# Sums of squares of the dilated q and k taken out of the PSUM eviction into scheduled ScalarE steps of their own

A Trainium2 kernel in raw Bass, reviewed for correctness before it was run.

## The reference

~~~python
import math
import jax, jax.numpy as jnp
from jax import lax
import numpy as np
D_MODEL = 1024
BATCH = 1
SEQ = 256
DEPTH = 2
RMS_EPS = 1e-6
ROPE_THETA = 10000.0
ATTN_Q_BLOCK = 128
MLA_HEADS = 4
MLA_NOPE_DIM = 128
MLA_ROPE_DIM = 64
MLA_V_DIM = 128
MLA_QK_DIM = MLA_NOPE_DIM + MLA_ROPE_DIM
MLA_Q_RANK = 384
MLA_KV_RANK = 256
MLA_WIDTH = MLA_HEADS * MLA_V_DIM
DN_HEADS = 4
DN_HEAD_DIM = 128
DN_WIDTH = DN_HEADS * DN_HEAD_DIM
DN_CONV = 4
DN_CHUNK = 64
DIL_WINDOWS = (128, 512, 2048)
DIL_DILATIONS = (1, 4, 16)
DIL_GROUPS = 3
DIL_HEADS_PER_GROUP = 4
DIL_HEAD_DIM = 128
DIL_QKV_WIDTH = DIL_GROUPS * DIL_HEADS_PER_GROUP * DIL_HEAD_DIM
DIL_WIDTH = DIL_HEADS_PER_GROUP * DIL_HEAD_DIM
DIL_BLOCK = 128
N_BRANCHES = 3
BRANCH_WIDTH = 512
IN_SPLITS = (MLA_Q_RANK, MLA_KV_RANK + MLA_ROPE_DIM, MLA_WIDTH,
             3 * DN_WIDTH, DN_HEADS, DN_HEADS, DN_WIDTH,
             3 * DIL_QKV_WIDTH, DIL_WIDTH,
             N_BRANCHES * D_MODEL)
IN_WIDTH = (MLA_Q_RANK + MLA_KV_RANK + MLA_ROPE_DIM + MLA_WIDTH
            + 3 * DN_WIDTH + 2 * DN_HEADS + DN_WIDTH
            + 3 * DIL_QKV_WIDTH + DIL_WIDTH + N_BRANCHES * D_MODEL)
kernel_name = "hybrid_mla_gdn_dilated_gated_merge"
def rms_norm(x, g):
    xf = x.astype(jnp.float32)
    y = xf * lax.rsqrt(jnp.mean(xf * xf, axis=-1, keepdims=True) + RMS_EPS)
    return (y * g.astype(jnp.float32)).astype(x.dtype)
def l2_normalize(x):
    return x * lax.rsqrt(jnp.sum(x * x, axis=-1, keepdims=True) + 1e-6)
def rope_tables(positions, dim):
    inv_freq = 1.0 / (ROPE_THETA ** (jnp.arange(0, dim, 2, dtype=jnp.float32) / dim))
    ang = positions.astype(jnp.float32)[..., None] * inv_freq
    return jnp.cos(ang), jnp.sin(ang)
def apply_rope(x, cos, sin):
    half = x.shape[-1] // 2
    xf = x.astype(jnp.float32)
    x1, x2 = xf[..., :half], xf[..., half:]
    c, s = cos[:, :, None, :], sin[:, :, None, :]
    return jnp.concatenate([x1 * c - x2 * s, x2 * c + x1 * s], axis=-1).astype(x.dtype)
def split_last(t, sizes):
    cuts, acc = [], 0
    for size in sizes[:-1]:
        acc += size
        cuts.append(acc)
    return jnp.split(t, cuts, axis=-1)
def causal_depthwise_conv(x, w):
    k = w.shape[0]
    return lax.conv_general_dilated(
        x, w[:, None, :].astype(x.dtype), window_strides=(1,), padding=[(k - 1, 0)],
        dimension_numbers=('NWC', 'WIO', 'NWC'), feature_group_count=x.shape[-1])
def causal_block_attention(q, k, v, scale):
    B, S, H, dk = q.shape
    dv = v.shape[-1]
    nb = S // ATTN_Q_BLOCK
    q_blocks = jnp.moveaxis(q.reshape(B, nb, ATTN_Q_BLOCK, H, dk), 1, 0)
    k_pos = jnp.arange(S)
    def one_block(args):
        q_blk, blk = args
        s = jnp.einsum('bqhd,bkhd->bhqk', q_blk, k, preferred_element_type=jnp.float32) * scale
        q_pos = blk * ATTN_Q_BLOCK + jnp.arange(ATTN_Q_BLOCK)
        s = jnp.where(k_pos[None, :] <= q_pos[:, None], s, -jnp.inf)
        p = jax.nn.softmax(s, axis=-1)
        return jnp.einsum('bhqk,bkhd->bqhd', p.astype(v.dtype), v)
    o = lax.map(one_block, (q_blocks, jnp.arange(nb)))
    return jnp.moveaxis(o, 0, 1).reshape(B, S, H, dv)
def mla_branch(q_lat, kv_lat, cos, sin, q_a_norm_g, w_q_b, kv_a_norm_g, w_kv_b, q_norm_g, k_norm_g):
    B, S, _ = q_lat.shape
    q = jnp.einsum('bsr,re->bse', rms_norm(q_lat, q_a_norm_g), w_q_b).reshape(B, S, MLA_HEADS, MLA_QK_DIM)
    c_kv, k_pe = kv_lat[..., :MLA_KV_RANK], kv_lat[..., MLA_KV_RANK:]
    kv = jnp.einsum('bsr,re->bse', rms_norm(c_kv, kv_a_norm_g), w_kv_b).reshape(B, S, MLA_HEADS, MLA_NOPE_DIM + MLA_V_DIM)
    k_nope, v = kv[..., :MLA_NOPE_DIM], kv[..., MLA_NOPE_DIM:]
    q_nope = rms_norm(q[..., :MLA_NOPE_DIM], q_norm_g[:MLA_NOPE_DIM])
    q_pe = apply_rope(rms_norm(q[..., MLA_NOPE_DIM:], q_norm_g[MLA_NOPE_DIM:]), cos, sin)
    k_nope = rms_norm(k_nope, k_norm_g[:MLA_NOPE_DIM])
    k_pe = apply_rope(rms_norm(k_pe, k_norm_g[MLA_NOPE_DIM:])[:, :, None, :], cos, sin)
    q_full = jnp.concatenate([q_nope, q_pe], axis=-1)
    k_full = jnp.concatenate([k_nope, jnp.broadcast_to(k_pe, (B, S, MLA_HEADS, MLA_ROPE_DIM))], axis=-1)
    o = causal_block_attention(q_full, k_full, v, MLA_QK_DIM ** -0.5)
    return o.reshape(B, S, MLA_WIDTH)
def chunk_gated_delta_rule(q, k, v, g, beta):
    B, S, H, dk = q.shape
    dv = v.shape[-1]
    C = DN_CHUNK
    N = S // C
    def chunks(t):
        t = jnp.moveaxis(t, 2, 1)
        return t.reshape(B, H, N, C, *t.shape[3:])
    q, k, v, g, beta = (chunks(t) for t in (q, k, v, g, beta))
    gc = jnp.cumsum(g, axis=-1)
    idx = jnp.arange(C)
    incl = idx[:, None] >= idx[None, :]
    strict = idx[:, None] > idx[None, :]
    decay = jnp.exp(jnp.where(incl, gc[..., :, None] - gc[..., None, :], -jnp.inf))
    k_beta = k * beta[..., None]
    lower = jnp.where(strict, jnp.einsum('bhncd,bhnmd->bhncm', k_beta, k) * decay, 0.0)
    rhs = jnp.concatenate([v * beta[..., None], k_beta * jnp.exp(gc)[..., None]], axis=-1)
    sol = lax.linalg.triangular_solve(lower + jnp.eye(C, dtype=lower.dtype), rhs, left_side=True, lower=True)
    u, w = sol[..., :dv], sol[..., dv:]
    qk = jnp.einsum('bhncd,bhnmd->bhncm', q, k) * decay
    def step(state, inp):
        q_i, k_i, u_i, w_i, gc_i, qk_i = inp
        v_new = u_i - jnp.einsum('bhcd,bhde->bhce', w_i, state)
        o_i = (jnp.einsum('bhcd,bhde->bhce', q_i * jnp.exp(gc_i)[..., None], state)
               + jnp.einsum('bhcm,bhme->bhce', qk_i, v_new))
        g_last = gc_i[..., -1:]
        state = (state * jnp.exp(g_last)[..., None]
                 + jnp.einsum('bhcd,bhce->bhde', k_i * jnp.exp(g_last - gc_i)[..., None], v_new))
        return state, o_i
    xs = tuple(jnp.moveaxis(t, 2, 0) for t in (q, k, u, w, gc, qk))
    state0 = jnp.zeros((B, H, dk, dv), jnp.float32)
    _, o = lax.scan(step, state0, xs)
    o = jnp.moveaxis(o, 0, 2).reshape(B, H, S, dv)
    return jnp.moveaxis(o, 1, 2)
def gated_deltanet_branch(qkv, a, b, conv_w, a_log, dt_bias, out_norm_g):
    B, S, _ = qkv.shape
    mixed = jax.nn.silu(causal_depthwise_conv(qkv, conv_w)).astype(jnp.float32)
    q, k, v = jnp.split(mixed, 3, axis=-1)
    q = l2_normalize(q.reshape(B, S, DN_HEADS, DN_HEAD_DIM)) * (DN_HEAD_DIM ** -0.5)
    k = l2_normalize(k.reshape(B, S, DN_HEADS, DN_HEAD_DIM))
    v = v.reshape(B, S, DN_HEADS, DN_HEAD_DIM)
    beta = jax.nn.sigmoid(b.astype(jnp.float32))
    g = -jnp.exp(a_log.astype(jnp.float32)) * jax.nn.softplus(a.astype(jnp.float32) + dt_bias.astype(jnp.float32))
    o = chunk_gated_delta_rule(q, k, v, g, beta)
    return rms_norm(o, out_norm_g).astype(qkv.dtype).reshape(B, S, DN_WIDTH)
def dilated_window_attention(q, k, v, window, dilation):
    B, S, H, hd = q.shape
    reach = window // dilation
    L = S // dilation
    nb = -(-L // DIL_BLOCK)
    Lp = nb * DIL_BLOCK
    def to_blocks(t):
        t = jnp.swapaxes(t.reshape(B, L, dilation, H, hd), 1, 2)
        t = jnp.pad(t, ((0, 0), (0, 0), (0, Lp - L), (0, 0), (0, 0)))
        return t.reshape(B, dilation, nb, DIL_BLOCK, H, hd)
    def with_previous(t):
        prev = jnp.pad(t[:, :, :-1], ((0, 0), (0, 0), (1, 0), (0, 0), (0, 0), (0, 0)))
        return jnp.concatenate([prev, t], axis=3)
    qb = to_blocks(q)
    kb = with_previous(to_blocks(k))
    vb = with_previous(to_blocks(v))
    s = jnp.einsum('bgnqhd,bgnkhd->bgnhqk', qb, kb, preferred_element_type=jnp.float32) * (hd ** -0.5)
    qi = jnp.arange(DIL_BLOCK)[:, None]
    kc = jnp.arange(2 * DIL_BLOCK)[None, :]
    dist = DIL_BLOCK + qi - kc
    band = (dist >= 0) & (dist <= reach)
    has_prev = (jnp.arange(nb) > 0)[:, None, None] | (kc >= DIL_BLOCK)[None]
    valid = band[None] & has_prev
    s = jnp.where(valid[:, None], s, -jnp.inf)
    m = jnp.max(s, axis=-1, keepdims=True)
    e = jnp.exp(s - m)
    den = jnp.sum(e, axis=-1)
    o = jnp.einsum('bgnhqk,bgnkhd->bgnqhd', e, vb.astype(jnp.float32)) / jnp.swapaxes(den, -1, -2)[..., None]
    lse = jnp.swapaxes(m[..., 0] + jnp.log(den), -1, -2)
    def from_blocks(t):
        t = t.reshape(B, dilation, Lp, *t.shape[4:])[:, :, :L]
        return jnp.swapaxes(t, 1, 2).reshape(B, S, *t.shape[3:])
    return from_blocks(o), from_blocks(lse)
def dilated_branch(qkv, cos, sin, q_norm_g, k_norm_g):
    B, S, _ = qkv.shape
    n_heads = DIL_GROUPS * DIL_HEADS_PER_GROUP
    q, k, v = (t.reshape(B, S, n_heads, DIL_HEAD_DIM) for t in jnp.split(qkv, 3, axis=-1))
    q = apply_rope(rms_norm(q, q_norm_g), cos, sin)
    k = apply_rope(rms_norm(k, k_norm_g), cos, sin)
    grp = (B, S, DIL_GROUPS, DIL_HEADS_PER_GROUP, DIL_HEAD_DIM)
    q, k, v = q.reshape(grp), k.reshape(grp), v.reshape(grp)
    outs, lses = [], []
    for gi in range(DIL_GROUPS):
        o_g, lse_g = dilated_window_attention(q[:, :, gi], k[:, :, gi], v[:, :, gi], DIL_WINDOWS[gi], DIL_DILATIONS[gi])
        outs.append(o_g)
        lses.append(lse_g)
    wts = jax.nn.softmax(jnp.stack(lses, axis=0), axis=0)
    o = jnp.sum(wts[..., None] * jnp.stack(outs, axis=0), axis=0)
    return o.reshape(B, S, DIL_WIDTH).astype(qkv.dtype)
def hybrid_layer(x, cos_r, sin_r, cos_h, sin_h, norm_g, w_in, mla_q_a_norm_g, mla_w_q_b,
                 mla_kv_a_norm_g, mla_w_kv_b, mla_q_norm_g, mla_k_norm_g, dn_conv_w, dn_a_log,
                 dn_dt_bias, dn_out_norm_g, dil_q_norm_g, dil_k_norm_g, w_branch, w_out):
    B, S, _ = x.shape
    h = rms_norm(x, norm_g)
    proj = jnp.einsum('bsd,de->bse', h, w_in)
    (q_lat, kv_lat, z_a, dn_qkv, dn_a, dn_b, z_b, dil_qkv, z_c, gate_logits) = split_last(proj, IN_SPLITS)
    y_a = mla_branch(q_lat, kv_lat, cos_r, sin_r, mla_q_a_norm_g, mla_w_q_b, mla_kv_a_norm_g,
                     mla_w_kv_b, mla_q_norm_g, mla_k_norm_g)
    y_b = gated_deltanet_branch(dn_qkv, dn_a, dn_b, dn_conv_w, dn_a_log, dn_dt_bias, dn_out_norm_g)
    y_c = dilated_branch(dil_qkv, cos_h, sin_h, dil_q_norm_g, dil_k_norm_g)
    ys = jnp.stack([y_a * jax.nn.silu(z_a), y_b * jax.nn.silu(z_b), y_c * jax.nn.silu(z_c)], axis=2)
    branch_out = jnp.einsum('bsnc,ncd->bsnd', ys, w_branch)
    gates = jax.nn.sigmoid(gate_logits.reshape(B, S, N_BRANCHES, D_MODEL))
    mixed = jnp.sum(gates * branch_out, axis=2)
    return x + jnp.einsum('bsd,de->bse', mixed, w_out)
def setup_inputs(seed: int = 0) -> dict:
    key = jax.random.key(seed)
    ks = jax.random.split(key, 24)
    f32 = jnp.float32
    def normal(k, shape, fan_in):
        return jax.random.normal(k, shape, f32) * (fan_in ** -0.5)
    def gain(k, shape):
        return 1.0 + 0.02 * jax.random.normal(k, shape, f32)
    x = jax.random.normal(ks[0], (BATCH, SEQ, D_MODEL), f32)
    offsets = jax.random.randint(ks[1], (BATCH, 1), 0, 1024, dtype=jnp.int32)
    positions = jnp.arange(SEQ, dtype=jnp.int32)[None, :] + offsets
    dt = jnp.exp(jax.random.uniform(ks[14], (DEPTH, DN_HEADS), f32, math.log(1e-3), math.log(1e-1)))
    return {
        "x": x,
        "positions": positions,
        "norm_g": gain(ks[2], (DEPTH, D_MODEL)),
        "w_in": normal(ks[3], (DEPTH, D_MODEL, IN_WIDTH), D_MODEL),
        "mla_q_a_norm_g": gain(ks[4], (DEPTH, MLA_Q_RANK)),
        "mla_w_q_b": normal(ks[5], (DEPTH, MLA_Q_RANK, MLA_HEADS * MLA_QK_DIM), MLA_Q_RANK),
        "mla_kv_a_norm_g": gain(ks[6], (DEPTH, MLA_KV_RANK)),
        "mla_w_kv_b": normal(ks[7], (DEPTH, MLA_KV_RANK, MLA_HEADS * (MLA_NOPE_DIM + MLA_V_DIM)), MLA_KV_RANK),
        "mla_q_norm_g": gain(ks[8], (DEPTH, MLA_QK_DIM)),
        "mla_k_norm_g": gain(ks[9], (DEPTH, MLA_QK_DIM)),
        "dn_conv_w": normal(ks[10], (DEPTH, DN_CONV, 3 * DN_WIDTH), DN_CONV),
        "dn_a_log": jnp.log(jax.random.uniform(ks[11], (DEPTH, DN_HEADS), f32, 1.0, 16.0)),
        "dn_dt_bias": dt + jnp.log(-jnp.expm1(-dt)),
        "dn_out_norm_g": gain(ks[12], (DEPTH, DN_HEAD_DIM)),
        "dil_q_norm_g": gain(ks[13], (DEPTH, DIL_HEAD_DIM)),
        "dil_k_norm_g": gain(ks[15], (DEPTH, DIL_HEAD_DIM)),
        "w_branch": normal(ks[16], (DEPTH, N_BRANCHES, BRANCH_WIDTH, D_MODEL), BRANCH_WIDTH),
        "w_out": normal(ks[17], (DEPTH, D_MODEL, D_MODEL), D_MODEL),
    }
def reference(x, positions, norm_g, w_in, mla_q_a_norm_g, mla_w_q_b, mla_kv_a_norm_g, mla_w_kv_b,
              mla_q_norm_g, mla_k_norm_g, dn_conv_w, dn_a_log, dn_dt_bias, dn_out_norm_g,
              dil_q_norm_g, dil_k_norm_g, w_branch, w_out):
    cos_r, sin_r = rope_tables(positions, MLA_ROPE_DIM)
    cos_h, sin_h = rope_tables(positions, DIL_HEAD_DIM)
    for layer in range(DEPTH):
        x = hybrid_layer(x, cos_r, sin_r, cos_h, sin_h, norm_g[layer], w_in[layer],
                         mla_q_a_norm_g[layer], mla_w_q_b[layer], mla_kv_a_norm_g[layer],
                         mla_w_kv_b[layer], mla_q_norm_g[layer], mla_k_norm_g[layer],
                         dn_conv_w[layer], dn_a_log[layer], dn_dt_bias[layer], dn_out_norm_g[layer],
                         dil_q_norm_g[layer], dil_k_norm_g[layer], w_branch[layer], w_out[layer])
    return x
_drawn_inputs = setup_inputs
def setup_inputs(seed=0):
    import zlib
    import numpy as np
    out = dict(_drawn_inputs(seed))
    spreads = {}
    factors = {'norm_g': 3.564,
     'mla_q_a_norm_g': 8.0,
     'mla_kv_a_norm_g': 8.0,
     'mla_q_norm_g': 8.0,
     'mla_k_norm_g': 8.0,
     'dn_out_norm_g': 6.846,
     'dil_q_norm_g': 8.0,
     'dil_k_norm_g': 8.0}
    for name, (base, spread) in spreads.items():
        noise = np.random.default_rng([zlib.crc32(name.encode()), seed]).standard_normal(out[name].shape)
        drawn = base * np.exp(spread * noise) if base else spread * noise
        out[name] = __import__('jax').numpy.asarray(drawn.astype(out[name].dtype))
    for name, factor in factors.items():
        out[name] = (out[name] * factor).astype(out[name].dtype)
    return out
~~~

## The kernel before

This version passed the check below.

Parts that the change does not touch are left out, as marked.

~~~python
from contextlib import ExitStack
import numpy as np
import concourse.bass as bass
from concourse import mybir
ALU = mybir.AluOpType
ACT = mybir.ActivationFunctionType
AX = mybir.AxisListType
F32 = mybir.dt.float32
F32R = mybir.dt.float32r
I32 = mybir.dt.int32
P = 128
NT = 2
S = NT * P
D = 1024
KC = D // P
H = 4
HD = 128
W = H * HD
CH = 64
DEPTH = 2
EPS = 1e-6
NEG = -1e30
Q_RANK, KV_RANK, ROPE = 384, 256, 64
QK = HD + ROPE
CONV = 4
GROUPS = 3
DILATIONS = (1, 4, 16)
BRANCHES = 3
SUB = 32
GROUPS_OF = 4
EACH = SUB // GROUPS_OF
SOLVE_FIRST, SOLVE_UNITS = 27, 10
PIECES = 2
WARM = 3
SMALL = 600
TABLES_BEHIND = 4, 14
APART = (1, 2)
ROOTS_BEHIND, SUMS_BEHIND = 20, 34
# ... lines 39 to 43 left out
IN_WIDTH = _at
A, B, C = 0, 1, 2
TWO_PI = 2.0 * np.pi
TWO_PI_PARTS = [6.28125]
TWO_PI_PARTS.append(float((np.float32(TWO_PI - 6.28125).view(np.uint32) & np.uint32(0xFFFFE000)).view(np.float32)))
TWO_PI_PARTS.append(float(np.float32(TWO_PI - sum(TWO_PI_PARTS))))
PI_BELOW = float(np.nextafter(np.float32(np.pi), np.float32(0)))
ROUND = 1.5 * 2.0 ** 23
# ... lines 52 to 66 left out
    return us + halves("out", 0, 512) + halves("out", 1, 512)
UNITS = unit_list()
NU = len(UNITS)
PIECES_ALL = DEPTH * NU * PIECES
RAW, SPLIT = 4, 5
ASIDE = 1
def piece_at(layer, u, p):
    return (layer * NU + u) * PIECES + p
def piece(nk, p):
    cut = (nk + 1) // 2
    return (0, cut) if p == 0 else (cut, nk)
def solve_parts():
    rows = list(range(0, SUB - 1, 2))
    cuts = [round(len(rows) * n / SOLVE_UNITS) for n in range(SOLVE_UNITS + 1)]
    return [rows[a:b] for a, b in zip(cuts, cuts[1:])]
def step_table():
    st = {u: [] for u in range(NU)}
    def put(u, *steps):
        st[u] += steps
    put(2, ("ahead",), ("dn_ea",), ("rstd_row",))
    put(3, ("dn_g0",), ("ahead",), ("dn_g1",), ("m_tables",))
    put(4, ("latT", 0), ("latT", 1), ("latT", 2))
    put(5, ("lat_norm",))
    put(6, ("kpe",))
    put(8, ("dn_cv", 0, 0), ("q_sq", 0), ("q_sq", 1), ("dn_cv", 0, 1))
    put(9, ("q_rs",), ("q_rope", 0), ("q_rope", 1), ("tr", "mkp", 0), ("ahead",), ("tr", "mqn", 0))
    put(10, ("tr", "mqn", 1), ("ahead",))
    put(11, ("dn_th", 0), ("dn_silu", 0))
    put(12, ("k_sq", 1), ("k_sq", 0), ("dn_gc",), ("dn_cv", 1, 0), ("k_rs",), ("tr", "mqp", 0), ("ahead",))
    put(13, ("k_norm",))
    put(14, ("dn_bT", 0, 0), ("dn_cv", 1, 1), ("tr", "mkn", 1), ("ahead",), ("dn_bT", 0, 1), ("dn_ss", 0),
        ("tr", "mkn", 0), ("dn_th", 1))
    put(15, ("ahead",), ("sc", "m", 0, 0), ("soft", "m", 0), ("sc", "m", 1, 1), ("sc", "m", 1, 0), ("soft", "m", 1))
    put(16, ("ahead",), ("pT", "m", 0, 0), ("dn_silu", 1))
    put(17, ("dn_cv", 2, 0), ("pT", "m", 1, 0), ("dn_bT", 1, 0), ("pv", "m", 0, 0), ("dn_bT", 1, 1))
    put(18, ("dn_ss", 1), ("pv", "m", 1, 1), ("m_out",), ("ahead",), ("dn_bE", 1, 0))
    put(19, ("d_rs", 0, 0))
    put(21, ("dn_bE", 1, 1), ("d_rope", 0, 0))
    put(22, ("dn_cv", 2, 1), ("tr", "dq", 0), ("dn_row", 0), ("dn_row", 1), ("tr", "dq", 1), ("ahead",), ("dn_kk", 0),
        ("d_rs", 0, 1), ("d_rope", 0, 1), ("d_scale", 0, 1), ("dn_th", 2), ("dn_silu", 2))
    put(23, ("dn_decay",))
    put(24, ("dn_kk", 1), ("dn_bT", 2, 0), ("dn_bT", 2, 1), ("dn_kkE", 0), ("dn_kkE", 1), ("ahead",), ("dn_qk", 0),
        ("tr", "dk", 0), ("tr", "dk", 1), ("dn_Uc",), ("dn_qk", 1), ("sc", 0, 0, 0), ("dn_G",), ("dn_qkE", 1))
    put(25, ("soft", 0, 0), ("dn_H",))
    put(26, ("pT", 0, 0, 0), ("dn_qkE", 0), ("sc", 0, 1, 1), ("d_rs", 1, 0), ("sc", 0, 1, 0), ("soft", 0, 1),
        ("d_rope", 1, 0))
    put(27, ("pT", 0, 1, 0), ("pv", 0, 0, 0))
    put(28, ("pT", 0, 1, 1), ("dn_S", 0), ("d_scale", 1, 0), ("ahead",), ("tr", "dq", 2), ("tr", "dq", 3),
        ("pv", 0, 1, 0), ("d_rs", 1, 1), ("d_rope", 1, 1))
    put(29, ("d_scale", 1, 1), ("ahead",), ("pv", 0, 1, 1))
    put(30, ("dn_S", 1), ("tr", "dk", 3), ("tr", "dk", 2), ("dn_S", 2), ("dn_S", 3), ("ahead",))
    put(31, ("ahead",), ("sc", 1, 0, 0), ("soft", 1, 0), ("sc", 1, 1, 0))
    put(32, ("d_rs", 2, 0), ("dn_S", 4), ("soft", 1, 1), ("ahead",), ("pT", 1, 0, 0), ("d_rope", 2, 0), ("dn_S", 5))
    put(33, ("pT", 1, 1, 0), ("pv", 1, 0, 0))
    put(34, ("d_scale", 2, 0), ("dn_S", 6), ("pv", 1, 1, 0), ("tr", "dq", 4), ("tr", "dq", 5), ("ahead",),
        ("d_rs", 2, 1), ("d_rope", 2, 1), ("dn_S", 7), ("d_scale", 2, 1), ("dn_S", 8), ("dn_S", 9))
    put(36, ("dn_T",), ("tr", "dk", 5), ("tr", "dk", 4), ("sc", 2, 0, 0))
    put(37, ("soft", 2, 0), ("dn_X",))
    put(38, ("sc", 2, 1, 0), ("pT", 2, 0, 0), ("soft", 2, 1), ("ahead",))
    put(39, ("dn_TX",), ("pT", 2, 1, 0), ("d_c0",), ("d_c1",), ("pv", 2, 0, 0), ("d_sum",), ("ahead",), ("d_first",))
    put(40, ("pv", 2, 1, 0), ("dn_X64",))
    put(41, ("d_add",), ("dn_TX64",), ("d_out",))
    put(42, ("dn_w",), ("dn_u", 0), ("ahead",), ("yT", 2, 1))
    put(43, ("yT", 2, 0), ("dn_ds",), ("dn_oc", 0), ("dn_u", 1))
    put(44, ("ahead",))
    put(45, ("dn_oc", 1), ("dn_o", 0), ("ahead",), ("dn_o", 1), ("dn_oss", 1), ("dn_oss", 0))
    put(48, ("dn_on",))
    put(49, ("b_out",), ("ahead",))
    put(50, ("yT", 1, 0), ("yT", 1, 1))
    put(54, ("mT", 0), ("ahead",), ("mT", 1))
    put(56, ("mT", 3))
    return st
def middle_table():
    return {
        18: [("pT", "m", 1, 1), ("pv", "m", 1, 0)],
        19: [("yT", 0, 0), ("d_tables",), ("yT", 0, 1)],
        37: [("dn_wide",)],
        44: [("dn_ws",)],
        56: [("mT", 2)],
    }
def last_part(a, t):
    return 0 if a in APART else t
def scores(a, t):
    return [("sc", a, t, j) for j in range(last_part(a, t) + 1)] + [("soft", a, t)]
def by_parity(u):
    return UNITS[u][:2] in [("dil", 3 * g + 2) for g in APART] + [("z", C)]
def whole(u):
    return UNITS[u][0] in ("qb", "kvb", "branch")
def evict_step(u):
    what, i = UNITS[u][:2]
    return ({"z": "evict_z", "branch": "evict_first" if i // 2 == A else "evict_last" if i == 2 * B + 1 else "evict_branch"}.get(what, "evict"), u)
def build_order():
    steps, middle = step_table(), middle_table()
    order = [(0, ("prep", 0, 0)), (0, ("xT", 0)), (0, ("prep", 0, 1)), (0, ("xT", 1)), (0, ("prep", 1, 0)), (0, ("prep", 1, 1)),
             (0, ("xT", 2)), (0, ("xT", 3)), (0, ("norm",))]
    def ahead(layer, u, p):
        q = piece_at(layer, u, p) + SPLIT - 1
        return [(q // (PIECES * NU), ("prep", q // PIECES % NU, q % PIECES))] if q < PIECES_ALL else []
# ... lines 165 to 181 left out
ORDER = build_order()
UNIT_BANKS = {
# ... lines 184 to 188 left out
STEP_BANK = {
# ... lines 190 to 234 left out
TURN, TURNS = {}, [0] * 8
# ... lines 236 to 239 left out
RAW_AT, RAW_TOTAL = [], [0] * RAW
# ... lines 241 to 243 left out
COUNT, PLACE = {}, {}
# ... lines 245 to 249 left out
ENDS = sum(ends(_u, PIECES - 1) for _u in range(NU))
GATES = [u[1] for u in UNITS if u[0] == "gate" and u[2] == 0]
# ... lines 252 to 257 left out
TAB_COLS = _at
TAB_FIRST, TAB_SECOND = TAB["tri"][0], TAB["not_tri"][0]
# ... lines 260 to 263 left out
GAIN_COLS = _at
ROWS_CONV, ROWS_NORM = CONV * 3 * H, KC
PRM_NORM, PRM_LAT = 0, ROWS_NORM
PRM_CONV = PRM_LAT + Q_RANK // P + KV_RANK // P
PRM_ROWS = PRM_CONV + ROWS_CONV
# ... lines 269 to 292 left out
def hybrid_trunk(nc, x, positions, norm_g, w_in, mla_q_a_norm_g, mla_w_q_b, mla_kv_a_norm_g, mla_w_kv_b,
                 mla_q_norm_g, mla_k_norm_g, dn_conv_w, dn_a_log, dn_dt_bias, dn_out_norm_g,
                 dil_q_norm_g, dil_k_norm_g, w_branch, w_out, tables, out):
    with ExitStack() as ctx:
        def sb(name, cols, dt=F32, rows=P):
            return ctx.enter_context(nc.sbuf_tensor(name, [rows, cols], dt))
        def sem(name):
            return ctx.enter_context(nc.semaphore(name))
# ... lines 301 to 364 left out
        PT = v3(atb(1024), 2)
# ... lines 366 to 419 left out
        def gains(name):
            a, n = GAIN[name]
            return gain[:, a:a + n]
        def d_slot(i):
            return 2 if i % 3 == 1 else i // 3 % 2
        ident = const("ident")
# ... lines 426 to 433 left out
        ps = [ctx.enter_context(nc.psum_tensor(f"bank{b}", [P, 512], F32)) for b in range(8)]
# ... lines 435 to 445 left out
        OPEN = 1
# ... lines 447 to 560 left out
        def _(pe):
# ... lines 562 to 624 left out
            def hd(buf, t, h):
                return buf[:, t, h * P:(h + 1) * P]
            def xT(step, layer):
                if layer > 0:
                    pe.wait_ge(*out_taken(step[1] // 2, layer - 1))
                else:
                    pe.wait_ge(start[f"x_loaded{step[1] // 2}"], 16)
                four(step, layer, square(xs, step[1]))
            def mT(step, layer):
                if step[1] % 2 == 0:
                    pe.wait_ge(*after("vector" if step[1] else "gpsimd", evict_step(unit_of("branch", 2 * B + step[1] // 2)), layer))
                four(step, layer, square(mixed, step[1]))
            def yT_step(step, layer):
                _, n, jp = step
                pe.wait_ge(*after("vector", {A: ("m_out",), B: ("b_out",), C: ("d_out",)}[n], layer))
                four(step, layer, square(z, jp))
            def latT(step, layer):
                j = step[1]
                pe.wait_ge(*block_taken(unit_of("latq", 0), layer))
                pe.wait_ge(*free(step, layer))
                b = banks(step)[0]
# ... lines 646 to 649 left out
            def tr_step(step, layer):
# ... lines 651 to 671 left out
                four(step, layer, lambda o, h: tr(o, src(h), ident))
            def sc(step, layer):
                _, a, t, j = step
                nk = (t + 1) * P
# ... lines 676 to 690 left out
                last.then_inc(bank_full[b], 1)
            def pT(step, layer):
                _, a, t, j = step
                pe.wait_ge(*after("scalar", ("soft", a, t), layer))
                def one(o, n):
                    h, k = (n, 0) if t == 0 or a in APART else (2 * j + n // 2, n % 2)
                    return tr(o, Sc[t][:, h, k * P:(k + 1) * P], ident)
                four(step, layer, one)
            def pv(step, layer):
                _, a, t, j = step
                pe.wait_ge(*taken(("pT", a, t, j), layer))
                pe.wait_ge(*block_taken(unit_of("kvb", 1) if a == "m" else unit_of("dil", 3 * a + 2), layer))
                if j == 0:
                    pe.wait_ge(*free(step, layer))
# ... lines 705 to 730 left out
            def rstd_row(step, layer):
                pe.wait_ge(*after("gpsimd", ("norm",), layer))
                pe.wait_ge(*free(step, layer))
                b = banks(step)[0]
# ... lines 735 to 737 left out
            def dn_bT(step, layer):
                _, i, t = step
                pe.wait_ge(*after("vector", ("dn_silu", i), layer))
                four(step, layer, lambda o, h: tr(o, feat[i][:, h, t * P:(t + 1) * P], ident))
            def feature_tile(buf, t, h):
                return buf[:, h, t * P:(t + 1) * P]
            def dn_kk(step, layer):
                t = step[1]
                pe.wait_ge(*after("vector", ("dn_silu", 1), layer))
                four(step, layer, lambda o, h: mm(o, feature_tile(kT, t, h), feature_tile(kT, t, h), start=True, stop=True))
            def dn_qk(step, layer):
                t = step[1]
                pe.wait_ge(*after("vector", ("dn_silu", 1), layer))
                four(step, layer, lambda o, h: mm(o, feature_tile(kT, t, h), feature_tile(qT, t, h), start=True, stop=True))
            def across(b, product):
# ... lines 753 to 836 left out
        def _(act):
            av = nc.scalar.activation
            def own_next(ins, layer):
                seen["scalar"] += 1
                ins.then_inc(own["scalar"], 1)
                act.wait_ge(own["scalar"], seen["scalar"])
            def prep(step, layer):
                _, u, p = step
                what, i, hf, nk, n = UNITS[u]
# ... lines 846 to 850 left out
                if q >= SPLIT:
                    act.wait_ge(*used(q - SPLIT))
                av(view(w_hi, q % SPLIT, k1 - k0, n), view(raw, q % RAW, k1 - k0, n), ACT.Copy).then_inc(hi_done, 1)
            def evict(step, layer):
                u = step[1]
# ... lines 856 to 858 left out
                if what == "latkv":
                    act.wait_ge(*after("gpsimd", ("norm",), layer))
                elif what in ("qb", "kvb") and i == 0:
                    act.wait_ge(*after("gpsimd", ("lat_norm",), layer))
                    if what == "kvb":
                        act.wait_ge(*after("scalar", ("q_sq", 1), layer))
                elif what == "dil" and i % 3 < 2:
                    if i == 0:
                        act.wait_ge(*full(("tr", "mkp", 0), layer))
                    else:
                        act.wait_ge(*after("vector", ("d_rope", (i - 1) // 3, 0) if i % 3 == 1 else ("d_rope", i // 3 - 1, 1), layer))
                elif what == "z" and i != A:
                    for j in range(2):
                        act.wait_ge(*full(("yT", {C: A, B: C}[i], j), layer))
                elif what == "gate":
                    if i == GATES[0]:
                        act.wait_ge(*full(("tr", "mqp", 0), layer))
                    else:
                        b = unit_of("branch", GATES[GATES.index(i) - 1])
                        act.wait_ge(*(block_taken(b, layer) if UNITS[b][1] // 2 == A else after("gpsimd", evict_step(b), layer)))
                    if i == GATES[1]:
                        act.wait_ge(*full(("tr", "dk", 2 * GROUPS - 1), layer))
                if by_parity(u):
                    act.wait_ge(*roots_there(layer))
                for t in range(NT):
                    if what == "dil" and i % 3 == 2 and t == 0:
                        if i > 2:
                            act.wait_ge(*full(("pv", i // 3 - 1, 1, 0), layer))
                        else:
                            act.wait_ge(*full(("pv", "m", 1, 0), layer))
                            act.wait_ge(*after("vector", ("m_out",), layer))
                    act.wait_ge(*full(bank_unit(u, t), layer))
                    b = unit_bank(u, t)
                    o = ps[b][:, 0:n]
                    if what == "latq":
                        av(ab[:, t, :], o[:, 0:2 * H], ACT.Copy, scale=rstd[:, t:t + 1])
                        dst, o, func, scale = lat[:, t, 0:Q_RANK], o[:, 2 * H:n], ACT.Copy, rstd[:, t:t + 1]
                    elif what == "latkv":
                        dst, func, scale = lat[:, t, Q_RANK:], ACT.Copy, rstd[:, t:t + 1]
                    elif what == "qb":
                        dst, func, scale = mq[:, t, i * n:(i + 1) * n], ACT.Copy, lrs[:, t, 0:1]
                    elif what == "kvb":
                        dst, func, scale = kv[:, t, i * n:(i + 1) * n], ACT.Copy, lrs[:, t, 1:2]
                    elif what == "dil":
                        dst, func, scale = (stg if i % 3 < 2 else dv)[:, t, :], ACT.Copy, (rstd_par if by_parity(u) else rstd)[:, t:t + 1]
                    elif what == "z":
                        dst, func, scale = z[:, t, :], ACT.Tanh, (hrstd_par if by_parity(u) else hrstd)[:, t:t + 1]
                    elif what == "gate":
                        dst, func, scale = gate[:, t, :], ACT.Tanh, hrstd[:, t:t + 1]
                    if what == "dil" and i % 3 < 2:
                        if t == 0 and i > 2:
                            act.wait_ge(*after("gpsimd", ("d_rs", i // 3 - 1, i % 3), layer))
                    ins = av(dst, o, func, scale=scale)
                    ins.then_inc(z_tanh[t] if what == "z" else bank_free[b], 1)
                    if what == "dil" and i % 3 < 2:
                        act.wait_ge(*block_taken(u, layer, t))
                        for h in range(H):
                            c = slice(h * HD, (h + 1) * HD)
                            ins = av(squares[:, c], dst[:, c], ACT.Square, accum_out=d_part[d_slot(i)][:, t, h:h + 1])
                        ins.then_inc(squares_done, 1)
            def q_sq(step, layer):
                i = step[1]
                act.wait_ge(*block_taken(unit_of("qb", i), layer, 0))
                act.wait_ge(*block_taken(unit_of("qb", i), layer))
                for t in range(NT):
                    for h in range(2 * i, 2 * i + 2):
                        for c, n, j in ((h * QK, HD, h), (h * QK + HD, ROPE, H + h)):
                            last = av(kv[:, t, c:c + n], mq[:, t, c:c + n], ACT.Square, scale=float(n ** -0.5), accum_out=hss[:, t, j:j + 1])
                last.then_inc(part("scalar", step), 1)
            def k_sq(step, layer):
                i = step[1]
                act.wait_ge(*block_taken(unit_of("kvb", i), layer, 0))
                act.wait_ge(*block_taken(unit_of("kvb", i), layer))
                for t in range(NT):
                    for h in range(2 * i, 2 * i + 2):
                        last = av(mknT[:, h, t * P:(t + 1) * P], kv[:, t, h * 2 * HD:h * 2 * HD + HD], ACT.Square,
                                  accum_out=hss[:, t, 2 * H + h:2 * H + h + 1])
                last.then_inc(part("scalar", step), 1)
            def norm(step, layer):
                for i in range(2):
                    act.wait_ge(start[f"x_loaded{i}"], 16)
                if layer > 0:
                    act.wait_ge(*out_taken(1, layer - 1))
                for t in range(NT):
                    last = av(mixed[:, t, :], xs[:, t, :], ACT.Square, accum_out=ss_x[:, t:t + 1])
                last.then_inc(part("scalar", step), 1)
            def split_hi(step, layer, k0, dst, scale, n=2):
                act.wait_ge(*full(step, layer))
                for j in range(n):
                    to = dst[0][:, k0 + j]
                    src = ps[banks(step)[0]][:, j * S:(j + 1) * S]
                    last = av(to, src if len(to.shape) == 2 else v3(src, NT), ACT.Copy, scale=scale(k0 + j))
                last.then_inc(part("scalar", step), 1)
            def xT(step, layer):
                if layer > 0:
                    act.wait_ge(*used(piece_at(layer, -2 if step[1] < 2 else -1, 1)))
                else:
                    act.wait_ge(start["rows_copied"], 1)
                split_hi(step, layer, 2 * step[1], hT, lambda c: prm_col(layer, PRM_NORM + c))
            def mT(step, layer):
                split_hi(step, layer, 2 * step[1], hT, lambda c: 0.5)
            def latT(step, layer):
                j = step[1]
                if layer == j == 0:
                    act.wait_ge(start["rows_copied"], 2)
                split_hi(step, layer, 2 * j, yT, lambda c: prm_col(layer, PRM_LAT + c), 2 if j < 2 else 1)
            def yT_step(step, layer):
                _, n, j = step
                act.wait_ge(*used(piece_at(layer, {A: unit_of("kvb", 1), C: unit_of("branch", 2 * A + 1), B: unit_of("branch", 2 * C + 1)}[n], 1)))
                split_hi(step, layer, 2 * j, [rejoined(v) for v in yT] if n == C else yT, lambda c: 1.0)
            def lat_norm(step, layer):
                act.wait_ge(*block_taken(unit_of("latq", 0), layer))
                junk = at[:, 0:NT * 704]
                for t in range(NT):
# ... lines 973 to 978 left out
            def dn_g0(step, layer):
                act.wait_ge(*after("vector", step, layer))
                av(bt, ab[:, :, H:2 * H], ACT.Tanh, scale=0.5)
                own_next(av(na, na, ACT.Exp), layer)
                av(lnp, na, ACT.Ln, bias=1.0).then_inc(part("scalar", step), 1)
            def dn_gc(step, layer):
                act.wait_ge(*after("vector", step, layer))
                av(egc, gcs[:, :, 0:H], ACT.Exp)
                av(edec, gdiff, ACT.Exp).then_inc(part("scalar", step), 1)
            def rstd_row_copy(step, layer):
                b = banks(step)[0]
                act.wait_ge(*full(step, layer))
                act.copy(row_of_roots, ps[b][:, 0:S]).then_inc(bank_free[b], 1)
            def dn_decay(step, layer):
                act.wait_ge(*after("vector", ("dn_row", 1), layer))
                av(d_Dt, d_Dt, ACT.Exp).then_inc(part("scalar", step), 1)
            def dn_Uc(step, layer):
                for t in range(NT):
# ... lines 997 to 1010 left out
            def dn_w(step, layer):
                b = banks(step)[0]
                act.wait_ge(*full(step, layer))
                act.copy(wT, ps[b][:, :]).then_inc(bank_free[b], 1)
            def dn_th(step, layer):
                if step[1] > 0:
                    act.wait_ge(*after("scalar", ("dn_ss", step[1] - 1), layer))
                act.wait_ge(*after("vector", ("dn_cv", step[1], 1), layer))
                av(th, conv[step[1]], ACT.Tanh).then_inc(part("scalar", step), 1)
            def dn_ss(step, layer):
                i = step[1]
# ... lines 1022 to 1028 left out
            def copies(step, layer):
# ... lines 1030 to 1052 left out
                    dst = PT[:, PLACE[(layer, step)] % 2, :]
                elif k == "pv":
                    if a[1] != a[2]:
                        return
                    dst = og[a[0]][:, a[1], :]
                else:
                    dst = vnew[:, t, :]
                act.copy(dst, src).then_inc(bank_free[b], 1)
            def pv(step, layer):
                _, a, t, j = step
                if a != "m" and j == last_part(a, t):
                    b = 4
                    if a == 2 and t == 0:
                        act.wait_ge(*sums_there(layer))
                    act.wait_ge(*full(("pv", a, t, 0), layer))
                    act.copy(og[(2, 1, 2)[a]][:, t, :], ps[b][:, :]).then_inc(bank_free[b], 1)
            def soft(step, layer):
                _, a, t = step
                n = 1 + a if a in APART else 0
                act.wait_ge(*after("vector", step, layer))
                for h in range(H):
                    s = Sc[t][:, h, 0:P] if a in APART else Sc[t][:, h, :]
                    scale = 1.0 if a in APART else (hrs if a == "m" else d_root[d_slot(3 * a)])[:, t, h:h + 1]
                    last = av(s, s, ACT.Exp, bias=nmx[:, n, t, h:h + 1], scale=scale, accum_out=den[:, n, t, h:h + 1])
                last.then_inc(part("scalar", step), 1)
            def d_c0(step, layer):
                act.wait_ge(*after("vector", step, layer))
                av(cexp, cexp, ACT.Exp).then_inc(part("scalar", step), 1)
            def d_first(step, layer):
                act.wait_ge(*after("vector", ("d_c1",), layer))
                act.wait_ge(*sums_there(layer))
                for t in range(NT):
                    for h in range(H):
                        o = og[0][:, t, h * HD:(h + 1) * HD]
                        last = av(o, o, ACT.Copy, scale=cexp[:, 0, t, h:h + 1])
                last.then_inc(part("scalar", step), 1)
            parts = {"prep": prep, "d_first": d_first, "evict": evict, "evict_z": evict, "norm": norm, "q_sq": q_sq, "k_sq": k_sq, "xT": xT, "mT": mT, "latT": latT, "yT": yT_step, "lat_norm": lat_norm,
                     "dn_ea": dn_ea, "rstd_row": rstd_row_copy, "dn_g0": dn_g0, "dn_gc": dn_gc, "dn_decay": dn_decay, "dn_Uc": dn_Uc, "dn_wide": dn_wide, "dn_w": dn_w, "dn_th": dn_th, "dn_ss": dn_ss, "pv": pv, "soft": soft, "d_c0": d_c0,
                     **dict.fromkeys(("tr", "pT", "dn_u"), copies)}
            act.dma_start(pos_i[:, :], positions.rearrange("b (t p) -> (b p) t", p=P), allow_slow_non_contiguous=True).then_inc(start["pos_loaded"], 16)
            act.dma_start(v3(prm_rows[PRM_NORM:PRM_NORM + ROWS_NORM, :], DEPTH), norm_g.rearrange("l (c p) -> c l p", p=P)).then_inc(start["first_rows"], 16)
            for r0, src in ((PRM_CONV, dn_conv_w.rearrange("l j (f p) -> (j f) l p", p=P)), (PRM_LAT, mla_q_a_norm_g.rearrange("l (c p) -> c l p", p=P)),
                            (PRM_LAT + Q_RANK // P, mla_kv_a_norm_g.rearrange("l (c p) -> c l p", p=P))):
                act.dma_start(v3(prm_rows[r0:r0 + src.shape[0], :], DEPTH), src).then_inc(start["rows_loaded"], 16)
            act.wait_ge(start["tab_first"], 16)
            av(ea[:, 0:1], const("half"), ACT.Sin)
            act.wait_ge(start["rows_T"], 1)
            for d in range(DEPTH):
                last = av(prm_all[:, d * PRM_ROWS:d * PRM_ROWS + ROWS_NORM], ps[2][:, d * ROWS_NORM:(d + 1) * ROWS_NORM], ACT.Copy)
            last.then_inc(start["rows_copied"], 1)
            for layer, step in ORDER:
                if (layer, step) == (0, ("norm",)):
                    act.wait_ge(start["rows_T"], 2)
                    for d in range(DEPTH):
                        a = d * PRM_ROWS
                        av(prm_all[:, a + PRM_LAT:a + PRM_CONV], ps[3][:, a + PRM_LAT:a + PRM_CONV], ACT.Copy)
                        last = av(prm_all[:, a + PRM_CONV:a + PRM_ROWS], ps[3][:, a + PRM_CONV:a + PRM_ROWS], ACT.Copy, scale=0.5)
                    last.then_inc(start["rows_copied"], 1)
                    act.wait_ge(start["angles"], 1)
                    av(angle, angle, ACT.Sin).then_inc(start["sines"], 1)
                if step[0] in parts:
                    parts[step[0]](step, layer)
        @block.vector
        def _(dve):
            tt, ts, stt = nc.vector.tensor_tensor, nc.vector.tensor_scalar, nc.vector.scalar_tensor_tensor
            def own_next(ins, layer):
                seen["vector"] += 1
                ins.then_inc(own["vector"], 1)
                dve.wait_ge(own["vector"], seen["vector"])
            def prep(step, layer):
                _, u, p = step
                what, i, hf, nk, n = UNITS[u]
                q = piece_at(layer, u, p)
# ... lines 1126 to 1130 left out
                tt(view(w_lo, q % SPLIT, k1 - k0, n), view(raw, q % RAW, k1 - k0, n),
                   view(w_hi, q % SPLIT, k1 - k0, n).bitcast(F32), ALU.subtract).then_inc(lo_done, 1)
            def evict(step, layer):
                u = step[1]
                what, i, hf, nk, n = UNITS[u]
                if what == "z":
                    for t in range(NT):
                        dve.wait_ge(z_tanh[t], layer * BRANCHES + (A, C, B).index(i) + 1)
                        b = unit_bank(u, t)
                        stt(z[:, t, :], z[:, t, :], 1.0, ps[b][:, 0:n], ALU.add, ALU.mult).then_inc(bank_free[b], 1)
                elif what == "branch":
                    dve.wait_ge(*block_taken(unit_of("gate", i), layer))
                    if i // 2 == A and i % 2 == 0:
                        dve.wait_ge(*after("scalar", ("norm",), layer))
                    for t in range(NT):
                        dve.wait_ge(*full(bank_unit(u, t), layer))
                        dst = mixed[:, t, (i % 2) * n:(i % 2 + 1) * n] if i // 2 == A else gate[:, t, :]
                        b = unit_bank(u, t)
                        ins = stt(dst, gate[:, t, :], 1.0, ps[b][:, 0:n], ALU.add, ALU.mult)
                        ins.then_inc(bank_free[b], 1)
                        if step[0] == "evict_last":
                            dve.wait_ge(*taken(bank_unit(u, t), layer))
                            dve.wait_ge(*after("gpsimd", evict_step(unit_of("branch", 2 * C + 1)), layer))
                            m = mixed[:, t, (i % 2) * n:(i % 2 + 1) * n]
                            ins = tt(m, m, gate[:, t, :], ALU.add)
                    if step[0] == "evict_last":
                        ins.then_inc(part("vector", step), 1)
                elif what == "dn":
                    if i == 0:
# ... lines 1160 to 1165 left out
                elif what == "out":
                    for t in range(NT):
# ... lines 1168 to 1170 left out
                        tt(xs[:, t, c], xs[:, t, c], ps[b][:, 0:n], ALU.add).then_inc(bank_free[b], 1)
            def split_lo(step, layer, k0, dst, scale, n=2):
                b = banks(step)[0]
                dve.wait_ge(*after("scalar", step, layer))
# ... lines 1175 to 1178 left out
                last.then_inc(bank_free[b], 1)
            def xT(step, layer):
                split_lo(step, layer, 2 * step[1], hT, lambda c: prm_col(layer, PRM_NORM + c))
            def mT(step, layer):
                split_lo(step, layer, 2 * step[1], hT, lambda c: 0.5)
            def latT(step, layer):
                j = step[1]
                split_lo(step, layer, 2 * j, yT, lambda c: prm_col(layer, PRM_LAT + c), 2 if j < 2 else 1)
            def yT_step(step, layer):
                split_lo(step, layer, 2 * step[2], [rejoined(v) for v in yT] if step[1] == C else yT, lambda c: 1.0)
            def dn_g0(step, layer):
                dve.wait_ge(gains_loaded, (layer + 1) * (7 * 16))
                dve.wait_ge(*block_taken(unit_of("latq", 0), layer))
                own_next(tt(a1, ab[:, :, 0:H], gains("dt").unsqueeze(1).broadcast_to([P, NT, H]), ALU.add), layer)
                stt(na, a1, -1.0, a1, ALU.mult, ALU.min).then_inc(part("vector", step), 1)
# ... lines 1194 to 1211 left out
            def dn_cv(step, layer):
                _, i, j = step
                if layer == i == j == 0:
                    dve.wait_ge(start["rows_copied"], 2)
                dve.wait_ge(*block_taken(unit_of("dn", i), layer, j))
                def tap(k, n):
                    c = PRM_CONV + (CONV - 1 - k) * (3 * H) + i * H + 2 * j + n
# ... lines 1219 to 1222 left out
                for k in range(1, CONV):
# ... lines 1224 to 1226 left out
                    if k < CONV - 1:
                        own_next(ins, layer)
                ins.then_inc(part("vector", step), 1)
            def dn_silu(step, layer):
                i = step[1]
                dve.wait_ge(*after("scalar", ("dn_th", i), layer))
                stt(conv[i], th, 1.0, conv[i], ALU.add, ALU.mult).then_inc(part("vector", step), 1)
            def dn_bT(step, layer):
# ... lines 1235 to 1267 left out
            def dn_H(step, layer):
# ... lines 1269 to 1275 left out
                own_next(last, layer)
            def dn_S(step, layer):
                for k in solve_parts()[step[1]]:
                    j, v = k // GROUPS_OF + 1, k // 2 % 2
# ... lines 1280 to 1351 left out
            def b_out(step, layer):
                dve.wait_ge(*after("gpsimd", ("dn_on",), layer))
                dve.wait_ge(*block_taken(unit_of("z", B), layer))
                for t in range(NT):
                    last = tt(heads(o_sb[:, t, :]), heads(o_sb[:, t, :]), per_head(ors[:, t, :]), ALU.mult)
                own_next(last, layer)
                tt(z, z, o_sb, ALU.mult).then_inc(part("vector", step), 1)
            def k_norm(step, layer):
# ... lines 1360 to 1365 left out
                last.then_inc(part("vector", step), 1)
            def sc(step, layer):
                _, a, t, j = step
                b = banks(step)[0]
# ... lines 1370 to 1376 left out
                tt(Sc[t][:, hs, 0:nk], ps[b][:, :].rearrange("p (h k) -> p h k", k=nk), m.unsqueeze(1).broadcast_to([P, n, nk]), ALU.add)\
                    .then_inc(bank_free[b], 1)
            def soft(step, layer):
                _, a, t = step
                n = 1 + a if a in APART else 0
                for j in range(last_part(a, t) + 1):
                    dve.wait_ge(*taken(("sc", a, t, j), layer))
                if a in APART:
                    own_next(nc.vector.tensor_reduce(mx[:, n, t, :], Sc[t][:, :, 0:P], AX.X, ALU.max), layer)
                    ts(nmx[:, n, t, :], mx[:, n, t, :], -1.0, None, ALU.mult).then_inc(part("vector", step), 1)
                    return
                own_next(nc.vector.tensor_reduce(mx[:, n, t, :], Sc[t], AX.X, ALU.max), layer)
                dve.wait_ge(*after("gpsimd", ("q_rs",) if a == "m" else ("d_rs", a, 0), layer))
                root = hrs[:, t, 0:H] if a == "m" else d_root[d_slot(3 * a)][:, t, :]
                stt(nmx[:, n, t, :], mx[:, n, t, :], -1.0, root, ALU.mult, ALU.mult).then_inc(part("vector", step), 1)
            def pv(step, layer):
                _, a, t, j = step
                if a != "m" or j != last_part(a, t):
                    return
                dve.wait_ge(*after("scalar", ("soft", a, t), layer))
                own_next(nc.vector.reciprocal(mr[:, t, :], den[:, 0, t, :]), layer)
                own_next(ts(mr[:, t, :], mr[:, t, :], hrstd[:, t:t + 1], None, ALU.mult), layer)
# ... lines 1399 to 1664 left out
def kernel(**inputs):
# ... lines 1666 to 1673 left out
    args = [nc.dram_tensor(f"in_{name}", a.shape, mybir.dt.from_np(a.dtype), kind="ExternalInput").ap() for name, a in arrays.items()]
    args.append(nc.dram_tensor("out", arrays["x"].shape, F32, kind="ExternalOutput").ap())
# ... lines 1676 to 1679 left out
~~~

## The change

The ScalarE eviction of a dilated q or k projection no longer computes the per-head sums of squares; it only copies PSUM to `stg` and frees the bank. A new step `d_sq` does the squaring, placed in the step table just before the `d_rs` step that consumes it. Tile 1's bank should be released without tile 0's four Square activations in its way, and the two tiles' copies can run back to back. The values, destinations and `squares_done` increments stay as they were.

~~~diff
--- before.py
+++ after.py
@@ -99,28 +99,28 @@
     put(15, ("ahead",), ("sc", "m", 0, 0), ("soft", "m", 0), ("sc", "m", 1, 1), ("sc", "m", 1, 0), ("soft", "m", 1))
     put(16, ("ahead",), ("pT", "m", 0, 0), ("dn_silu", 1))
     put(17, ("dn_cv", 2, 0), ("pT", "m", 1, 0), ("dn_bT", 1, 0), ("pv", "m", 0, 0), ("dn_bT", 1, 1))
     put(18, ("dn_ss", 1), ("pv", "m", 1, 1), ("m_out",), ("ahead",), ("dn_bE", 1, 0))
-    put(19, ("d_rs", 0, 0))
+    put(19, ("d_sq", 0, 0), ("d_rs", 0, 0))
     put(21, ("dn_bE", 1, 1), ("d_rope", 0, 0))
     put(22, ("dn_cv", 2, 1), ("tr", "dq", 0), ("dn_row", 0), ("dn_row", 1), ("tr", "dq", 1), ("ahead",), ("dn_kk", 0),
-        ("d_rs", 0, 1), ("d_rope", 0, 1), ("d_scale", 0, 1), ("dn_th", 2), ("dn_silu", 2))
+        ("d_sq", 0, 1), ("d_rs", 0, 1), ("d_rope", 0, 1), ("d_scale", 0, 1), ("dn_th", 2), ("dn_silu", 2))
     put(23, ("dn_decay",))
     put(24, ("dn_kk", 1), ("dn_bT", 2, 0), ("dn_bT", 2, 1), ("dn_kkE", 0), ("dn_kkE", 1), ("ahead",), ("dn_qk", 0),
         ("tr", "dk", 0), ("tr", "dk", 1), ("dn_Uc",), ("dn_qk", 1), ("sc", 0, 0, 0), ("dn_G",), ("dn_qkE", 1))
     put(25, ("soft", 0, 0), ("dn_H",))
-    put(26, ("pT", 0, 0, 0), ("dn_qkE", 0), ("sc", 0, 1, 1), ("d_rs", 1, 0), ("sc", 0, 1, 0), ("soft", 0, 1),
+    put(26, ("pT", 0, 0, 0), ("dn_qkE", 0), ("sc", 0, 1, 1), ("d_sq", 1, 0), ("d_rs", 1, 0), ("sc", 0, 1, 0), ("soft", 0, 1),
         ("d_rope", 1, 0))
     put(27, ("pT", 0, 1, 0), ("pv", 0, 0, 0))
     put(28, ("pT", 0, 1, 1), ("dn_S", 0), ("d_scale", 1, 0), ("ahead",), ("tr", "dq", 2), ("tr", "dq", 3),
-        ("pv", 0, 1, 0), ("d_rs", 1, 1), ("d_rope", 1, 1))
+        ("pv", 0, 1, 0), ("d_sq", 1, 1), ("d_rs", 1, 1), ("d_rope", 1, 1))
     put(29, ("d_scale", 1, 1), ("ahead",), ("pv", 0, 1, 1))
     put(30, ("dn_S", 1), ("tr", "dk", 3), ("tr", "dk", 2), ("dn_S", 2), ("dn_S", 3), ("ahead",))
     put(31, ("ahead",), ("sc", 1, 0, 0), ("soft", 1, 0), ("sc", 1, 1, 0))
-    put(32, ("d_rs", 2, 0), ("dn_S", 4), ("soft", 1, 1), ("ahead",), ("pT", 1, 0, 0), ("d_rope", 2, 0), ("dn_S", 5))
+    put(32, ("d_sq", 2, 0), ("d_rs", 2, 0), ("dn_S", 4), ("soft", 1, 1), ("ahead",), ("pT", 1, 0, 0), ("d_rope", 2, 0), ("dn_S", 5))
     put(33, ("pT", 1, 1, 0), ("pv", 1, 0, 0))
     put(34, ("d_scale", 2, 0), ("dn_S", 6), ("pv", 1, 1, 0), ("tr", "dq", 4), ("tr", "dq", 5), ("ahead",),
-        ("d_rs", 2, 1), ("d_rope", 2, 1), ("dn_S", 7), ("d_scale", 2, 1), ("dn_S", 8), ("dn_S", 9))
+        ("d_sq", 2, 1), ("d_rs", 2, 1), ("d_rope", 2, 1), ("dn_S", 7), ("d_scale", 2, 1), ("dn_S", 8), ("dn_S", 9))
     put(36, ("dn_T",), ("tr", "dk", 5), ("tr", "dk", 4), ("sc", 2, 0, 0))
     put(37, ("soft", 2, 0), ("dn_X",))
     put(38, ("sc", 2, 1, 0), ("pT", 2, 0, 0), ("soft", 2, 1), ("ahead",))
     put(39, ("dn_TX",), ("pT", 2, 1, 0), ("d_c0",), ("d_c1",), ("pv", 2, 0, 0), ("d_sum",), ("ahead",), ("d_first",))
@@ -904,19 +904,20 @@
                     elif what == "z":
                         dst, func, scale = z[:, t, :], ACT.Tanh, (hrstd_par if by_parity(u) else hrstd)[:, t:t + 1]
                     elif what == "gate":
                         dst, func, scale = gate[:, t, :], ACT.Tanh, hrstd[:, t:t + 1]
-                    if what == "dil" and i % 3 < 2:
-                        if t == 0 and i > 2:
-                            act.wait_ge(*after("gpsimd", ("d_rs", i // 3 - 1, i % 3), layer))
-                    ins = av(dst, o, func, scale=scale)
-                    ins.then_inc(z_tanh[t] if what == "z" else bank_free[b], 1)
-                    if what == "dil" and i % 3 < 2:
-                        act.wait_ge(*block_taken(u, layer, t))
-                        for h in range(H):
-                            c = slice(h * HD, (h + 1) * HD)
-                            ins = av(squares[:, c], dst[:, c], ACT.Square, accum_out=d_part[d_slot(i)][:, t, h:h + 1])
-                        ins.then_inc(squares_done, 1)
+                    av(dst, o, func, scale=scale).then_inc(z_tanh[t] if what == "z" else bank_free[b], 1)
+            def d_sq(step, layer):
+                _, g, k = step
+                i = 3 * g + k
+                if g > 0:
+                    act.wait_ge(*after("gpsimd", ("d_rs", g - 1, k), layer))
+                for t in range(NT):
+                    act.wait_ge(*block_taken(unit_of("dil", i), layer, t))
+                    for h in range(H):
+                        c = slice(h * HD, (h + 1) * HD)
+                        ins = av(squares[:, c], stg[:, t, c], ACT.Square, accum_out=d_part[d_slot(i)][:, t, h:h + 1])
+                    ins.then_inc(squares_done, 1)
             def q_sq(step, layer):
                 i = step[1]
                 act.wait_ge(*block_taken(unit_of("qb", i), layer, 0))
                 act.wait_ge(*block_taken(unit_of("qb", i), layer))
@@ -1085,9 +1086,9 @@
                     for h in range(H):
                         o = og[0][:, t, h * HD:(h + 1) * HD]
                         last = av(o, o, ACT.Copy, scale=cexp[:, 0, t, h:h + 1])
                 last.then_inc(part("scalar", step), 1)
-            parts = {"prep": prep, "d_first": d_first, "evict": evict, "evict_z": evict, "norm": norm, "q_sq": q_sq, "k_sq": k_sq, "xT": xT, "mT": mT, "latT": latT, "yT": yT_step, "lat_norm": lat_norm,
+            parts = {"prep": prep, "d_first": d_first, "evict": evict, "evict_z": evict, "norm": norm, "q_sq": q_sq, "d_sq": d_sq, "k_sq": k_sq, "xT": xT, "mT": mT, "latT": latT, "yT": yT_step, "lat_norm": lat_norm,
                      "dn_ea": dn_ea, "rstd_row": rstd_row_copy, "dn_g0": dn_g0, "dn_gc": dn_gc, "dn_decay": dn_decay, "dn_Uc": dn_Uc, "dn_wide": dn_wide, "dn_w": dn_w, "dn_th": dn_th, "dn_ss": dn_ss, "pv": pv, "soft": soft, "d_c0": d_c0,
                      **dict.fromkeys(("tr", "pT", "dn_u"), copies)}
             act.dma_start(pos_i[:, :], positions.rearrange("b (t p) -> (b p) t", p=P), allow_slow_non_contiguous=True).then_inc(start["pos_loaded"], 16)
             act.dma_start(v3(prm_rows[PRM_NORM:PRM_NORM + ROWS_NORM, :], DEPTH), norm_g.rearrange("l (c p) -> c l p", p=P)).then_inc(start["first_rows"], 16)
~~~

## The check

The check is the build for the chip, then a run in the instruction-level simulator with its race detector on. The run must end, and the outputs must be finite and agree with the reference within bounds. The ways it can end:

A. it passes
B. a data race: two accesses to the same memory (SBUF, PSUM or DRAM) that nothing orders, a PSUM bank conflict among them
C. a semaphore race: a wait that different increments can meet, or an increment or clear that is not ordered with a wait and can change what the wait sees
D. deadlock or hang: instructions wait on each other for ever, whether the build finds the cycle, the simulator stops, or the run times out
E. NaN or inf turns up in an output or on the way
F. wrong values: finite, but they differ from the reference by more than the check allows
G. a read of memory that was never written or still holds another tile's data, or an access out of bounds
H. the build refuses the kernel: no space, an operand or instruction that the hardware rules do not allow, or a check of the builder such as low-precision accumulation
I. the chip stops the program with an error

## The review, before the run

The change touches `stg`, `squares`, `d_part`, `bank_free` and `squares_done`, and the order of ScalarE's program. `build_order`, `d_rs` and `d_rope` are not shown.

**Counts on `squares_done`.** Before, each dilated q or k unit gave one increment per tile: 2 × 6 = 12 per layer. `d_sq` gives `ins.then_inc(squares_done, 1)` per tile, with six table entries per layer, again 12. The order (0,0), (0,1), (1,0), (1,1), (2,0), (2,1) follows i = 0, 1, 3, 4, 6, 7. Safe.

**`bank_free`.** One increment per tile remains on the eviction copy. Safe.

**`d_part` reuse.** q uses slots 0, 1, 0 and k always slot 2. The wait for `("d_rs", g - 1, k)` moved with the writes it protects. Group 0 had no such wait before either. Safe.

**`stg` read after write on ScalarE.** `d_sq` waits `block_taken(unit_of("dil", i), layer, t)` before reading `stg[:, t, c]`. That covers the copy of the same tile. Safe.

**`stg` reuse.** The next eviction still waits for `d_rope` of the previous use. Each `d_sq` is listed before its own `d_rope` and, by the apparent unit spacing, before the next eviction into `stg`. If `d_rope` writes in place, its unseen wait keeps the same counts.

**Deadlock.** ScalarE would block on itself if a `d_sq` preceded its own eviction in ORDER. `q_sq` and `k_sq` have the same shape: a ScalarE step waiting on ScalarE evictions. Each `d_sq` sits directly before a `d_rs` that already needed those sums. A hang is unlikely, though `build_order` is hidden.

**`squares`, the place that deserves the least trust.** It is a junk output with no tile index: both tiles write `squares[:, c]` for the same four 128-column ranges.
- In the old order, tile 0's four Squares came first, then the copy of tile 1, then `act.wait_ge(*block_taken(u, layer, t))` for that copy.
- That copy was issued after tile 0's Squares. Waiting for its completion therefore also ordered tile 0's writes to `squares` before tile 1's. The wait served both the read of `stg` and this write after write.
- In the new order, both copies are issued in the eviction, before any Square. The `bank_free` value awaited at t = 1 comes from a copy older than tile 0's Squares.
- Tile 0's last Square increments `squares_done`, but ScalarE never waits on it. Nothing but issue order stands between tile 0, h = 0 writing `squares[:, 0:128]` and tile 1, h = 0 writing the same bytes. The other three heads are alike.

Whether a write after write on one engine counts as a race can be judged from the passing kernel.
- `q_sq` writes junk into `kv`, and the `kvb` eviction on the same engine waits `after("scalar", ("q_sq", 1), layer)` before writing `kv`.
- `dn_th` waits on ScalarE's own `dn_ss` before rewriting `th`, which fits the same hazard.
- Other visible junk outputs are disjoint: `mixed[:, t, :]` in `norm`, `mknT[:, h, t * P:...]` in `k_sq`. `lat_norm` reserves `NT * 704` columns.

The kernel treats same-engine overlap as needing a semaphore, and `d_sq` has lost the one it had. The hardware probably writes in order and nobody reads `squares`, so the values would be right. The race detector should still object.

Between different `d_sq` steps, the wait on the later unit's copy, issued after the earlier Squares, supplies the order. The gap is only between the two tiles of one step, first at `("d_sq", 0, 0)` in layer 0.

**Numerics and legality.** Same function, operands and accumulator shape; no new allocation. Safe.

A: 0.17
B: 0.70
C: 0.02
D: 0.06
E: 0.01
F: 0.02
G: 0.01
H: 0.01
I: 0.00

Forecast: B

## The result

The version failed with a data race.

~~~text
RaceCondition: Single-core race (core 0)
WRITE(dn) without proper synchronization with prior op WRITE(dn) which is Activation instruction #168, but this WRITE is only synchronized with Activation instructions through #151.
Prior Instruction I-5646 : ACT Activation wait:S[bank_free0]>=7 out=[dt.float32@dn_set+8704:[[10240, 128], [1, 128]], dt.float32@sm_set+224:[[600, 128], [1, 1]]] in=[dt.float32@at_set+2560:[[10880, 128], [1, 128]], 0, 1, 0] func=ActivationFunctionType.Square 
Current Instruction I-5651 : ACT Activation wait:S[bank_free1]>=8 out=[dt.float32@dn_set+8704:[[10240, 128], [1, 128]], dt.float32@sm_set+236:[[600, 128], [1, 1]]] in=[dt.float32@at_set+3072:[[10880, 128], [1, 128]], 0, 1, 0] func=ActivationFunctionType.Square 
~~~

## The repair

A later version passed the same check. Against the failing version:

~~~diff
--- before.py
+++ after.py
@@ -907,18 +907,20 @@
                         dst, func, scale = gate[:, t, :], ACT.Tanh, hrstd[:, t:t + 1]
                     av(dst, o, func, scale=scale).then_inc(z_tanh[t] if what == "z" else bank_free[b], 1)
             def d_sq(step, layer):
                 _, g, k = step
                 i = 3 * g + k
                 if g > 0:
                     act.wait_ge(*after("gpsimd", ("d_rs", g - 1, k), layer))
                 for t in range(NT):
                     act.wait_ge(*block_taken(unit_of("dil", i), layer, t))
+                    if layer + i + t > 0:
+                        act.wait_ge(squares_done, squares_there(i, layer, t)[1] - 1)
                     for h in range(H):
                         c = slice(h * HD, (h + 1) * HD)
                         ins = av(squares[:, c], stg[:, t, c], ACT.Square, accum_out=d_part[d_slot(i)][:, t, h:h + 1])
                     ins.then_inc(squares_done, 1)
             def q_sq(step, layer):
                 i = step[1]
                 act.wait_ge(*block_taken(unit_of("qb", i), layer, 0))
                 act.wait_ge(*block_taken(unit_of("qb", i), layer))
                 for t in range(NT):
~~~

## Why

The fault is in the new `d_sq`. Its loop over `t` writes the same scratch bytes for both tiles:

`ins = av(squares[:, c], stg[:, t, c], ACT.Square, accum_out=d_part[d_slot(i)][:, t, h:h + 1])`

The slice `c` depends on `h` only. The one wait inside the loop is `act.wait_ge(*block_taken(unit_of("dil", i), layer, t))`, which waits for the eviction copy of tile `t`.

Before the change, ScalarE issued copy 0, Squares of tile 0, copy 1, a wait for copy 1, then Squares of tile 1. Copy 1 came after tile 0's Squares in ScalarE's program, so waiting for its completion also covered those Squares. The wait did two jobs: it ordered the read of `stg[:, 1, :]`, and it ordered the second write of `squares`.

After the change the eviction issues copy 0 and copy 1 together, and `d_sq` comes later. Its wait for copy 1 still orders the read of `stg`. It now concerns an instruction older than tile 0's Squares and says nothing about them.

The message shows this pair.
- Both instructions are `ActivationFunctionType.Square` and write `dn_set+8704`, 128 columns.
- Their inputs, `at_set+2560` and `at_set+3072`, lie 512 apart, which is one tile of `stg` (4 × 128 columns).
- Their accumulator outputs differ, `sm_set+224` and `sm_set+236`, so `d_part` is not the clash.
- The first waits for `bank_free0`, the second for `bank_free1`. These are the waits before the first head of each tile, so the pair is head 0 of tile 0 and head 0 of tile 1.
- The prior write is Activation #168, while the current one is synchronized only through #151. That is 17 Activation instructions too early, which fits a wait for a copy older than tile 0's Squares.

The repair adds two lines:

`if layer + i + t > 0:`

`act.wait_ge(squares_done, squares_there(i, layer, t)[1] - 1)`

`squares_done` is incremented by the last Square of each tile. `squares_there` is not printed; read as giving the count after this tile, its value minus one is the count after the previous tile. For the first step of layer 0 that would be 1 at `t` = 1. ScalarE then waits for tile 0's Squares before it writes `squares` again. The guard skips only the very first tile, which has no predecessor.

This is a cure, not a silencing: a real semaphore wait on the earlier writer's completion, and the check passed with it. At `t` = 0 of later steps the wait is perhaps redundant, since the copy awaited there appears to come after the preceding `d_sq`. That was not run separately.

The table entries, the `parts` entry, the moved `("d_rs", g - 1, k)` wait and the single increment per copy have no part in the message, and the repair leaves them alone.

The evidence does not settle which `d_sq` trip was reported, nor which instruction #151 is. The lines that place those are left out above.

## On a chip

Probably only the checker objects: in the visible code `squares` is a scratch output that nothing reads, the wanted sums go to separate `d_part` columns, and the Trainium skill's TensorE page describes ScalarE's queue as strict FIFO. This rests on the code shown and that page; the failing version was not run on a chip, and left-out lines might use the same bytes.

## The review in hindsight

The review was right in letter and cause. The deciding step was to ask what the old wait covered beyond its evident purpose: "The wait served both the read of `stg` and this write after write." It then compared issue order in the two versions: "The `bank_free` value awaited at t = 1 comes from a copy older than tile 0's Squares." The message confirms this with #168 against #151, and with a Square that still carries a `bank_free1` wait.

The second useful step was to settle from the passing kernel whether two writes on one engine need a semaphore. The `kvb` eviction's wait on `("q_sq", 1)`, both on ScalarE, gave that support before the run.

One statement went further than the evidence: that the gap would be met "first at `("d_sq", 0, 0)` in layer 0". It is likely, but the report does not name the step.

## What to carry to other kernels

When instructions are moved out of a loop into a step of their own, list what each remaining wait used to imply about everything issued before its signal, not only the buffer it names. A wait on an instruction that now comes earlier can keep its count and still lose part of its cover. Scratch outputs that are written only to be thrown away count too: the race detector reported two writes by one engine to the same bytes. The repair waits for the previous writer's own increment; indexing such a buffer by trip (not run here) would still leave its reuse by later steps to be checked for order.
